# A change to a kernel

A Trainium2 kernel in Tile. Each change is traced through the code before it is run; then its result is given, and at the end why.

## The inputs

From the reference program:

~~~python
D_MODEL = 1024
BATCH = 1
SEQ = 2048
DEPTH = 1
DEC_BATCH = 1
DEC_SEQ = 2048
PAST_LEN = 128
N_MEM = 256
HEAD_DIM = 64
D_HYENA = 512
D_CONF = 256
D_XATTN = 256
N_XHEADS = D_XATTN // HEAD_DIM
D_MIX = D_HYENA + D_CONF + D_XATTN
SHORT_K = 3
CONF_K = 31
FILT_BANDS = 16
FILT_EMB = 1 + 2 * FILT_BANDS
FILT_HIDDEN = 64
DECAY_TARGET = 1e-2
FAST_DECAY_PCT = 0.3
SLOW_DECAY_PCT = 1.5
EPS = 1e-6
P_HY_U = 3 * D_HYENA
P_HY_G = D_HYENA
P_CF_GLU = 2 * D_CONF
P_CF_G = D_CONF
P_XA_Q = D_XATTN
P_XA_G = D_XATTN
D_IN = P_HY_U + P_HY_G + P_CF_GLU + P_CF_G + P_XA_Q + P_XA_G
SPLITS = (P_HY_U,
          P_HY_U + P_HY_G,
          P_HY_U + P_HY_G + P_CF_GLU,
          P_HY_U + P_HY_G + P_CF_GLU + P_CF_G,
          P_HY_U + P_HY_G + P_CF_GLU + P_CF_G + P_XA_Q)
kernel_name = "hybrid_hyena_conformer_memattn_encoder"
_drawn_inputs = setup_inputs
def setup_inputs(seed: int = 0) -> dict:
    key = jax.random.key(seed)
    ks = iter(jax.random.split(key, 40))
    def nrm(shape, scale):
        return jax.random.normal(next(ks), shape, jnp.float32) * scale
    def gain(shape):
        return 1.0 + nrm(shape, 0.02)
    return {
        "x_prompt": nrm((BATCH, SEQ, D_MODEL), 1.0),
        "x_sample": nrm((DEC_BATCH, DEC_SEQ, D_MODEL), 1.0),
        "mem_prompt": nrm((BATCH, N_MEM, D_MODEL), 1.0),
        "mem_sample": nrm((DEC_BATCH, N_MEM, D_MODEL), 1.0),
        "norm_g": gain((DEPTH, D_MODEL)),
        "mem_norm_g": gain((DEPTH, D_MODEL)),
        "w_in": nrm((DEPTH, D_MODEL, D_IN), D_MODEL ** -0.5),
        "hy_short_w": nrm((DEPTH, SHORT_K, P_HY_U), SHORT_K ** -0.5),
        "hy_short_b": nrm((DEPTH, P_HY_U), 0.01),
        "hy_f_w1": nrm((DEPTH, FILT_EMB, FILT_HIDDEN), FILT_EMB ** -0.5),
        "hy_f_b1": nrm((DEPTH, FILT_HIDDEN), 0.1),
        "hy_f_fr1": 1.0 + nrm((DEPTH, FILT_HIDDEN), 0.05),
        "hy_f_w2": nrm((DEPTH, FILT_HIDDEN, FILT_HIDDEN), FILT_HIDDEN ** -0.5),
        "hy_f_b2": nrm((DEPTH, FILT_HIDDEN), 0.1),
        "hy_f_fr2": 1.0 + nrm((DEPTH, FILT_HIDDEN), 0.05),
        "hy_f_w3": nrm((DEPTH, FILT_HIDDEN, FILT_HIDDEN), FILT_HIDDEN ** -0.5),
        "hy_f_b3": nrm((DEPTH, FILT_HIDDEN), 0.1),
        "hy_f_fr3": 1.0 + nrm((DEPTH, FILT_HIDDEN), 0.05),
        "hy_f_w4": nrm((DEPTH, FILT_HIDDEN, 2 * D_HYENA), 0.03 * FILT_HIDDEN ** -0.5),
        "hy_skip": nrm((DEPTH, D_HYENA), 0.1),
        "cf_dw_w": nrm((DEPTH, CONF_K, D_CONF), CONF_K ** -0.5),
        "cf_dw_b": nrm((DEPTH, D_CONF), 0.01),
        "cf_ln_g": gain((DEPTH, D_CONF)),
        "cf_ln_b": nrm((DEPTH, D_CONF), 0.01),
        "xa_w_kv": nrm((DEPTH, D_MODEL, 2 * D_XATTN), D_MODEL ** -0.5),
        "w_out": nrm((DEPTH, D_MIX, D_MODEL), D_MIX ** -0.5),
        "final_g": gain((D_MODEL,)),
    }
def setup_inputs(seed=0):
    import zlib
    import numpy as np
    out = dict(_drawn_inputs(seed))
    spreads = {}
    factors = {'norm_g': 8.0,
     'mem_norm_g': 64.0,
     'hy_short_b': 25.333,
     'hy_f_b1': 3.551,
     'hy_f_fr1': 8.0,
     'hy_f_fr2': 8.0,
     'hy_f_fr3': 8.0,
     'cf_dw_b': 64.0,
     'cf_ln_g': 64.0,
     'cf_ln_b': 64.0,
     'final_g': 7.837}
    for name, (base, spread) in spreads.items():
        noise = np.random.default_rng([zlib.crc32(name.encode()), seed]).standard_normal(out[name].shape)
        drawn = base * np.exp(spread * noise) if base else spread * noise
        out[name] = __import__('jax').numpy.asarray(drawn.astype(out[name].dtype))
    for name, factor in factors.items():
        out[name] = (out[name] * factor).astype(out[name].dtype)
    return out
~~~

## The kernel

This version passes the check below. Parts that the changes do not touch are left out, as marked.

~~~python
import math
from collections import deque
from contextlib import ExitStack, contextmanager
import numpy as np
import concourse.bass as bass
import concourse.tile as tile
from concourse import mybir
from concourse._compat import with_exitstack
F32 = mybir.dt.float32
F32R = mybir.dt.float32r
BF16 = mybir.dt.bfloat16
AF = mybir.ActivationFunctionType
ALU = mybir.AluOpType
AX = mybir.AxisListType
P = 128
L = 2048
D = 1024
KC = D // P
NB = 4
TB = 512
EPS = 1e-6
CK = 31
CH = CK // 2
MAGIC = 12582912.0
C1, C2, C3 = 6.28125, 0.0019350051879882812, 3.0199159819e-07
PI_SAFE = 3.1415925
COL_X0, COL_X1, COL_V, COL_ZH = 0, 512, 1024, 1536
COL_CV, COL_CG, COL_ZC, COL_Q, COL_ZX = 2048, 2304, 2560, 2816, 3072
def _tables():
    f32 = np.float32
    n = np.arange(L, dtype=f32)
    t = (n / f32(L - 1)).astype(f32)
    step = (np.arange(16, dtype=f32) / f32(15)).astype(f32)
    bands = (f32(1e-4) * (f32(1) - step) + f32(15) * step).astype(f32)
    ang = ((f32(2.0 * math.pi / L) * bands)[None, :] * n[:, None]).astype(f32)
    z = np.concatenate([t[:, None], np.cos(ang), -np.sin(ang)], axis=1).astype(f32)
    lo, hi = math.log(1e-2) / 1.5, math.log(1e-2) / 0.3
    s = (np.arange(512, dtype=f32) / f32(511)).astype(f32)
    deltas = np.abs(f32(lo) * (f32(1) - s) + f32(hi) * s).astype(f32)
    n1 = np.arange(64)
    n2 = np.arange(64)
    m = 64 * n1[:, None] + n2[None, :]
    pos = np.where(m < L, m, (2 * L - m) % L)
    zt = np.zeros((66, 64, 32), f32)
    zt[:33] = z[pos[:32].T].transpose(2, 0, 1)
    zt[33:] = z[pos[32:].T].transpose(2, 0, 1)
    negt = -t[pos].reshape(64, 32, 2).transpose(2, 0, 1).reshape(128, 32)
    k1 = np.arange(64)
    phi = 2 * np.pi * ((m[:32, :, None] * k1[None, None, :]) % 4096) / 4096
    c, sn = np.cos(phi), np.sin(phi)
    t1 = np.zeros((2, 2, 32, 32, 2, 64))
    for q in range(2):
        cq, sq = c[:, q::2], sn[:, q::2]
        t1[q, 0, :, :, 0], t1[q, 0, :, :, 1] = cq, -sq
        t1[q, 1, :, :, 0], t1[q, 1, :, :, 1] = sq, cq
    t4 = np.zeros((2, 64, 64, 2, 32))
    ct, st = c.transpose(2, 1, 0) / 4096, sn.transpose(2, 1, 0) / 4096
    t4[0, :, :, 0], t4[1, :, :, 0] = ct, -st
    t4[0, :, :, 1], t4[1, :, :, 1] = st, ct
    kk = np.arange(32)
    ph = 2 * np.pi * ((m[:, :, None] * kk[None, None, :]) % 4096) / 4096
    tf = np.zeros((2, 64, 32, 2, 32))
    for q in range(2):
        tf[q, :, :, 0], tf[q, :, :, 1] = np.cos(ph)[:, q::2], -np.sin(ph)[:, q::2]
        tf[q, :, :, 1, 0] = ((-1.0) ** n1)[:, None]
    psi = 2 * np.pi * ((n2[:, None] * n2[None, :]) % 64) / 64
    cp, sp = np.cos(psi), np.sin(psi)
    def s2(cc, ss):
        return np.block([[cc, -ss], [ss, cc]])
    def s3(cc, ss):
        return np.block([[cc, ss], [-ss, cc]])
    cpr, spr = cp[:, ::-1], sp[:, ::-1]
    kz = s2(cp, sp)
    kz[64:] = 0
    th = 2 * np.pi * n2[:, None] / 128
    kh = np.zeros((128, 128))
    kh[64:, :64] = np.cos(th) * cp - np.sin(th) * sp
    kh[64:, 64:] = -np.cos(th) * sp - np.sin(th) * cp
    fr = (4 * np.arange(16)[:, None, None] + np.arange(2)[None, :, None] + 2 * np.arange(2)).reshape(-1)
    fr = np.concatenate([fr, 64 + fr])
    sf = s2(cp, sp)[fr]
    kz, kh = kz[fr], kh[fr]
    stab = np.stack([s2(cp, sp), s2(cpr, spr), s3(cp.T, sp.T), s3(cpr.T, spr.T), kz, kh, sf], axis=1)
    out = {
        "zt": zt.reshape(66, L), "negt": negt, "delta": np.tile(deltas[None], (128, 1)),
        "t1": t1.reshape(128, 32, 128), "t4": t4.reshape(128, 64, 64), "tf": tf.reshape(128, 32, 64),
        "stab": stab, "ident": np.eye(128),
    }
    return {k: np.ascontiguousarray(v, dtype=f32) for k, v in out.items()}
@with_exitstack
def kernel_body(ctx: ExitStack, tc: tile.TileContext, a: dict):
    nc = tc.nc
    LEAD, PF = 8, 0
    NBT, F5, F2, ML, LP, HB = 6, 2, 3, 0, 1, 4
    PS = bass.MemoryType.PSUM
    xs = (a["x_prompt"], a["x_sample"])
    mems = (a["mem_prompt"], a["mem_sample"])
    outs = (a["y0"], a["y1"])
    dram = ctx.enter_context(tc.tile_pool(name="dram", bufs=1, space=bass.MemoryType.DRAM))
    HD = [[dram.tile([P, L + 2 * CH], F32, name=f"hd{g}{c}") for c in range(2)] for g in range(2)]
    SZ = [[dram.tile([P, L], F32, name=f"sz{g}{c}") for c in range(2)] for g in range(2)]
    QS = [[dram.tile([2, 64, 2, L], F32R, name=f"qs{g}{c}") for c in range(2)] for g in range(2)]
    ZX = [[dram.tile([P, L], F32, name=f"zx{g}{c}") for c in range(2)] for g in range(2)]
    KB = [dram.tile([P, 2048], F32R, name=f"kb{g}") for g in range(2)]
    VT = [dram.tile([P, 512], F32, name=f"vt{g}") for g in range(2)]
    YN = [[dram.tile([P, L], F32, name=f"yn{g}{c}") for c in range(2)] for g in range(2)]
    WS = [dram.tile([26, P, D], F32R, name=f"ws{j}") for j in range(2)]
    UU = dram.tile([4, P, 2 * L], F32, name="uu")
    GG = dram.tile([2, 4, P, L], F32, name="gg")
    XF = dram.tile([16, 257, 512], F32, name="xf")
    X1 = dram.tile([64, 129, 512], F32, name="x1d")
    AA = dram.tile([64, 129, 512], F32, name="aa")
    const = ctx.enter_context(tc.tile_pool(name="const", bufs=1))
    tiny = ctx.enter_context(tc.tile_pool(reuse_waits="tile", name="tiny", bufs=4))
    ident = const.tile([P, P], F32, name="ident")
    va = const.tile([P, 70], F32, name="va")
    vb = const.tile([P, 68], F32, name="vb")
    nc.gpsimd.dma_start(ident, a["ident"])
    nc.gpsimd.dma_start(va, a["va"])
    ones = const.tile([P, P], F32R, name="ones")
    one = const.tile([P, 1], F32, name="one")
    nc.gpsimd.memset(one, 1.0 / 256)
    nc.scalar.copy(ones, one.broadcast_to([P, P]))
    wf = const.tile([P, 384], F32, name="wf")
    dk = const.tile([P, TB + 32], F32, name="dk")
    eps = const.tile([P, 1], F32, name="eps")
    nc.gpsimd.memset(eps, EPS)
    mhalf = const.tile([P, 1], F32, name="mhalf")
    nc.gpsimd.memset(mhalf, -0.5)
    cnt = [0]
    def nm(s):
        cnt[0] += 1
        return f"{s}_{cnt[0]}"
    def psum(c, **tags):
        pools = {t: c.enter_context(tc.tile_pool(reuse_waits="tile", name=nm("ps" + t), bufs=b, space=PS)) for t, b in tags.items()}
        def mk(t):
            return lambda: pools[t].tile([P, TB], F32, tag=t, name=nm(t))
        return [mk(t) for t in tags]
    bgq, fq = deque(), deque()
    pace = {"block": 0, "credit": 0.0, "last": {id(bgq): -1, id(fq): -1}}
    @contextmanager
    def in_order(engines=(nc.tensor, nc.scalar)):
        first = len(nc.cur_bb.bb.instructions)
        yield
        code = list(nc.cur_bb.bb.instructions)
        for e in engines:
            last = next((x for x in reversed(code[:first]) if x.engine == e.engine), None)
            for x in code[first:]:
                if x.engine == e.engine:
                    if last is not None:
                        tc.add_manual_dep(x, last.name, mybir.DependencyInfo(
                            mybir.DependencyClass.NoSync, mybir.DependencyReason.DATA), reason="in_order")
                    last = x
    def background(us):
        pace["block"] += 1
        pace["credit"] = min(pace["credit"], us) + us
        chained = set()
        while pace["credit"] > 0:
            for q in (fq, bgq):
                if not q:
                    continue
                cost, chain, fn = q[0]
                if chain and (id(q) in chained or pace["last"][id(q)] == pace["block"]):
                    continue
                if chain:
                    chained.add(id(q))
                q.popleft()
                with in_order():
                    fn()
                pace["last"][id(q)] = pace["block"]
                pace["credit"] -= cost
                break
            else:
                break
    def drain(q):
        while q:
            q.popleft()[2]()
    def chans(d, g, n):
        return d[g, :, :, n * 64:(n + 2) * 64].rearrange("k c m -> c k m")
    def load_u(q, u, n):
        q.dma_start(u.rearrange("p k i t -> p k (i t)"), UU[:, :, n * P:(n + 2) * P].rearrange("k c t -> c k t"))
    def trans_u(tp, u, i):
        for k in range(4):
            nc.tensor.transpose(tp[:, k * P:(k + 1) * P], u[:, k, i], ident)
    def times_t1(px, th, tl, uh, ul):
        for j, (w, u) in enumerate(((th, uh), (tl, uh), (th, ul))):
            for s in range(2):
                r = slice(64 * s, 64 * s + 64)
                nc.tensor.matmul(px[s], w[r, :], u[r, :], start=j == 0, stop=j == 2)
    def split(hi, lo, src, sub_eng=None):
        nc.scalar.copy(hi, src)
        (sub_eng or nc.gpsimd).tensor_tensor(lo, src, hi.bitcast(F32), op=ALU.subtract)
    def rstd_of(src, junk):
        ss = tiny.tile([P, 1], F32, tag="ss", name=nm("ss"))
        nc.scalar.activation(junk, src, AF.Square, accum_out=ss)
        nc.vector.tensor_scalar(ss, ss, 1.0 / D, EPS, op0=ALU.mult, op1=ALU.add)
        nc.gpsimd.tensor_tensor(ss, ss, mhalf, op=ALU.pow)
        return ss
    with ExitStack() as c1:
        pj, tr, ms = psum(c1, pj=2, tr=2, ms=4)
        xtp = c1.enter_context(tc.tile_pool(reuse_waits="tile", name="xtp", bufs=4))
        bigp = c1.enter_context(tc.tile_pool(reuse_waits="tile", name="bigp", bufs=3))
        wp = c1.enter_context(tc.tile_pool(reuse_waits="tile", name="wp", bufs=4))
        smp = c1.enter_context(tc.tile_pool(reuse_waits="tile", name="smp", bufs=6))
        bgp = c1.enter_context(tc.tile_pool(reuse_waits="tile", name="bgp", bufs=2))
        def big(n=2048, dt=F32):
            return bigp.tile([P, n], dt, tag="big", name=nm("big"))
        def sm(n=TB, dt=F32):
            return smp.tile([P, n], dt, tag="sm", name=nm("sm"))
        def bt(n=TB, dt=F32):
            return bgp.tile([P, n], dt, tag="bg", name=nm("bg"), bufs=NBT)
        def ft(n=TB):
            return bgp.tile([P, n], F32, tag=f"f{n}", name=nm("f"), bufs=F5 if n == TB else F2)
        def cf_background(g):
            def start(st, b, c):
                hb = bt(TB + 2 * CH)
                nc.sync.dma_start(hb, HD[g][c][:, b * TB:b * TB + TB + 2 * CH])
                acc = bt()
                nc.gpsimd.tensor_scalar(acc, hb[:, 0:TB], vb[:, c:c + 1], vb[:, 62 + c:63 + c],
                                        op0=ALU.mult, op1=ALU.add)
                st["h", c], st["a", c], st["q", c] = hb, acc, hb[:, 0:TB]
            def tap(st, c, k):
                nc.vector.scalar_tensor_tensor(
                    st["a", c], st["h", c][:, k:k + TB], vb[:, 2 * k + c:2 * k + c + 1], st["a", c],
                    op0=ALU.mult, op1=ALU.add)
            def total(st, b):
                nc.gpsimd.tensor_tensor(st["q", 0], st["a", 0], st["a", 1], op=ALU.add)
            def mean(st):
                mp = ms()
                nc.tensor.matmul(mp, ones.bitcast(F32), st["q", 0], start=True, stop=True)
                return mp
            def center(st, b):
                mp = mean(st)
                for c in range(2):
                    nc.vector.tensor_tensor(st["a", c], st["a", c], mp, op=ALU.subtract)
            def squares(st, b):
                for c in range(2):
                    nc.scalar.activation(st["q", c], st["a", c], AF.Square)
                nc.gpsimd.tensor_tensor(st["q", 0], st["q", 0], st["q", 1], op=ALU.add)
            def var(st, b):
                vp = mean(st)
                nc.scalar.activation(st["q", 0], vp, AF.Sqrt, bias=eps)
                nc.vector.reciprocal(st["q", 0], st["q", 0])
                for c in range(2):
                    nc.gpsimd.tensor_tensor(st["a", c], st["a", c], st["q", 0], op=ALU.mult)
            def outp(st, b):
                for c in range(2):
                    z, acc = st["q", 1 - c], st["a", c]
                    nc.sync.dma_start(z, SZ[g][c][:, b * TB:(b + 1) * TB])
                    nc.scalar.activation(acc, acc, AF.Silu, bias=vb[:, 66 + c:67 + c], scale=vb[:, 64 + c:65 + c])
                    nc.gpsimd.tensor_tensor(acc, acc, z, op=ALU.mult)
                    nc.sync.dma_start(YN[g][c][:, b * TB:(b + 1) * TB], acc)
            def half(st, b, c):
                yield 0.0, False, lambda: start(st, b, c)
                for k in range(1, CK):
                    yield 0.9, False, lambda k=k: tap(st, c, k)
            sts, chain = [{} for _ in range(NB + 1)], []
            for b in range(NB + 1):
                first = list(half(sts[b], b, 0)) if b < NB else []
                n = -(-len(first) // 8)
                for i in range(8):
                    bgq.extend(chain[i:i + 1])
                    bgq.extend(first[i * n:(i + 1) * n])
                if b < NB:
                    bgq.extend(half(sts[b], b, 1))
                chain = [(us, True, lambda f=f, b=b: f and f(sts[b], b)) for us, f in (
                    (0.0, total), (0.0, None), (1.4, center), (0.0, None), (0.0, squares), (0.0, None), (3.4, var), (0.0, outp))]
        def filter_background():
            fb = big(2048, F32R)
            w4h, w4l, h2h, h2l = (fb[:, i * TB:(i + 1) * TB] for i in range(4))
            def start():
                raw = ft()
                nc.sync.dma_start(raw, a["wf"][:, 384:896])
                split(w4h, w4l, raw)
                nc.sync.dma_start(wf, a["wf"][:, 0:384])
                nc.sync.dma_start(dk[:, 0:TB], a["delta"])
                nc.sync.dma_start(dk[:, TB:TB + 32], a["negt"])
                for t in (h2h, h2l):
                    nc.scalar.activation(t, dk[:, 0:TB], AF.Copy, scale=0.0)
            fw = (wf[0:66, 0:128], wf[:, 128:256], wf[:, 256:384])
            W = 256
            def mlp(st, b, ly):
                if ly == 0:
                    st["h"] = ft(W)
                    nc.sync.dma_start(st["h"][0:66, :], a["zt"][:, b * W:(b + 1) * W])
                h, rows = st["h"], 66 if ly == 0 else P
                ps = ms()
                nc.tensor.matmul(ps[:, 0:W], fw[ly], h[0:rows, :], start=True, stop=True)
                y = ft(W)
                nc.vector.tensor_scalar(y, ps[:, 0:W], va[:, 64 + 2 * ly:65 + 2 * ly], va[:, 65 + 2 * ly:66 + 2 * ly],
                                        op0=ALU.add, op1=ALU.mult)
                k = h
                nc.gpsimd.tensor_scalar(k, y, 1.0 / (2 * math.pi), MAGIC, op0=ALU.mult, op1=ALU.add)
                nc.gpsimd.tensor_scalar(k, k, -MAGIC, 1.0, op0=ALU.add, op1=ALU.mult)
                for cst in (C1, C2, C3):
                    nc.vector.scalar_tensor_tensor(y, k, -cst, y, op0=ALU.mult, op1=ALU.add)
                nc.gpsimd.tensor_scalar(y, y, PI_SAFE, -PI_SAFE, op0=ALU.min, op1=ALU.max)
                st["h"] = y
            def sine(st, ly):
                y = st["h"]
                nc.scalar.activation(y, y, AF.Sin)
                if ly == 2:
                    for q in range(2):
                        r = slice(q * 64, (q + 1) * 64)
                        hv = [t.rearrange("p (n j) -> p n j", j=64)[r, :, q * 32:(q + 1) * 32] for t in (h2h, h2l)]
                        split(hv[0], hv[1], y[r, :].rearrange("p (n j) -> p n j", n=8))
# ... lines 307 to 325 left out
            def spec(b, n):
                n2p = b * 4 + n
                px, f, tf = (ms(), ms()), (tfs.pop(("fl", n2p - 1)), tfs.pop(("fl", n2p))), tfs.pop(n2p // 2)
                for h in range(2):
                    for q in range(2):
                        r, o = slice(64 * q, 64 * q + 64), slice(64 * h, 64 * h + 64)
                        nc.tensor.matmul(px[q][o, :], tf[r, o], f[h][r, :], start=True, stop=True)
                for q in range(2):
                    nc.scalar.copy(f[q], px[q])
                    nc.sync.dma_start(XF[n2p // 2, q * P:(q + 1) * P, :], f[q])
            fq.append((0.0, False, start))
            st = {}
            def step(b, i):
                if b >= 0 and i % 3 < 2:
                    taps(b, i // 3 * 2 + i % 3)
                if b >= 0 and i % 3 == 2:
                    spec(b, i // 3 * 2 + 1)
                if b < 7:
                    (sine if i % 2 else mlp)(st, *((i // 2,) if i % 2 else (b + 1, i // 2)))
            for b in range(-1, 8):
                for i in range(6):
                    us = (0.9 if b >= 0 and i % 3 < 2 else 0.0) + (1.8 if b < 7 and i % 2 == 0 else 0.0)
                    fq.append((us, True, lambda b=b, i=i: step(b, i)))
        xt = {}
        def normed(xb, src, rows_, g0):
            sq, ss = [], tiny.tile([P, 2], F32, tag="ss2", name=nm("ss"))
            acc = tiny.tile([P, 4], F32, tag="ss4", name=nm("acc"))
# ... lines 353 to 369 left out
        rs1 = const.tile([P, 16], F32, name="rs1")
        def squares_background():
            st = {}
            def rows_in(i):
                st[i] = big().rearrange("p (j d) -> p j d", j=2)
                nc.sync.dma_start(st[i], xs[1][0, i * 256:(i + 1) * 256, :].rearrange("(j p) d -> p j d", p=P))
            def rstd(i):
                t, ss = st.pop(i), rs1[:, 2 * i:2 * i + 2]
                for j in range(2):
                    nc.scalar.activation(t[:, j, :], t[:, j, :], AF.Square, accum_out=ss[:, j:j + 1])
                nc.vector.tensor_scalar(ss, ss, 1.0 / D / 65536, EPS / 65536, op0=ALU.mult, op1=ALU.add)
                nc.gpsimd.tensor_tensor(ss, ss, mhalf.broadcast_to([P, 2]), op=ALU.pow)
            for i in range(8):
                fq.append((0.0, True, lambda i=i: rows_in(i)))
                fq.append((0.2, True, lambda i=i: rstd(i)))
        def normed_known(xb, src, i):
            for k in range(0, KC, 4):
                nc.sync.dma_start(xb[:, k:k + 4, :], src[:, k:k + 4, :])
            dg, r = bt(), ms()[:, 0:256]
            for t in range(2):
                dt = dg[:, t * P:(t + 1) * P]
                nc.vector.tensor_scalar(dt, ident, rs1[:, 2 * i + t:2 * i + t + 1], None, op0=ALU.mult)
                nc.tensor.matmul(r[:, t * P:(t + 1) * P], ones.bitcast(F32), dt, start=True, stop=True)
            for k in range(KC):
                nc.vector.scalar_tensor_tensor(xb[:, k, :], xb[:, k, :], va[:, k:k + 1], r,
                                               op0=ALU.mult, op1=ALU.mult)
        def load_x(g, tb, mid=None):
            xn = []
            for h in range(2):
                if h and mid:
                    mid()
                xn.append(big().rearrange("p (k t) -> p k t", k=KC))
                if g:
                    normed_known(xn[h], a["xt"][g, tb, h], 2 * tb + h)
                else:
                    normed(xn[h], a["xt"][g, tb, h], xs[g][0, tb * TB + h * 256:tb * TB + (h + 1) * 256, :], 0)
            return xn
        def build_xt(tb, xn):
            xh = xtp.tile([P, KC, TB], F32R, tag="xh", name=nm("xh"))
            xl = xtp.tile([P, KC, TB], F32R, tag="xl", name=nm("xl"))
            for h in range(2):
                hs = slice(h * 256, (h + 1) * 256)
                for k in range(0, KC, 4):
                    ks = slice(k, k + 4)
                    nc.scalar.copy(xh[:, ks, hs], xn[h][:, ks, :])
                    (nc.gpsimd if k < LP else nc.vector).tensor_tensor(
                        xl[:, ks, hs], xn[h][:, ks, :], xh[:, ks, hs].bitcast(F32), op=ALU.subtract)
            xt[tb] = (xh, xl)
        def load_w(g, col, first=False):
            r, raws = [], []
            for h in range(2):
                if g == 0:
                    raws.append(sm())
                    nc.sync.dma_start(raws[h], a["win"][col // P, :, h * TB:(h + 1) * TB])
            if not first and g == 0:
                yield
            for h in range(2):
                hs = slice(h * TB, (h + 1) * TB)
                hi = wp.tile([P, TB], F32R, tag="whi", name=nm("whi"))
                lo = wp.tile([P, TB], F32R, tag="wlo", name=nm("wlo"))
                if g == 0:
                    split(hi, lo, raws[h], sub_eng=nc.vector if first and h else None)
                for t, d in ((hi, WS[0]), (lo, WS[1])):
                    t, d = t.bitcast(F32), d[col // P, :, hs].bitcast(F32)
                    nc.sync.dma_start(*((d, t) if g == 0 else (t, d)))
                r.append((hi, lo))
            yield r
        def proj(w, tb, n=TB):
            ps = pj()
            xh, xl = xt[tb]
            for t0 in range(0, TB, n):
                ts_ = slice(t0, t0 + n)
                for k in range(KC):
                    hi, lo = (t[:, (k % 4) * P:(k % 4 + 1) * P] for t in w[k // 4])
                    nc.tensor.matmul(ps[:, ts_], hi, xh[:, k, ts_], start=k == 0, stop=False)
                    nc.tensor.matmul(ps[:, ts_], hi, xl[:, k, ts_], start=False, stop=False)
                    nc.tensor.matmul(ps[:, ts_], lo, xh[:, k, ts_], start=False, stop=k == KC - 1)
            return ps
        LAG = 64
# ... lines 449 to 468 left out
        def scatter(pm, tok, n):
            return pm.rearrange("p (b a) -> p a b", a=32)[:, tok // 64:(tok + n) // 64, :]
        def rows(ap):
            return ap.rearrange("p (a b) -> p a b", b=64)
        def perm_out(pm, dst, ch, g):
            nc.sync.dma_start(dst[g, ch], pm)
        def gate(u, tb, cv):
            out, o, e = cv
            v = scatter(u, tb * TB - LAG + o, e - o)
            nc.gpsimd.tensor_tensor(v, v, out, op=ALU.mult)
        def hy_u(g, i):
            st = {}
            def x1(tb, ps):
                if tb == 0:
                    st["u"] = big()
                hy_conv(st, ps, 4 + i, tb, st["u"])
            def v(tb, ps):
                gate(st["u"], tb, hy_conv(st, ps, 8 + i, tb))
                if tb == NB - 1:
                    nc.scalar.dma_start(UU[i].rearrange("c (n g t) -> c n g t", g=2, t=32)[:, :, g, :],
                                        st["u"].rearrange("p (n t) -> p n t", t=32))
            return [(COL_X1 + i * P, x1), (COL_V + i * P, v)]
        def hy_g(g, i):
            st = {}
            def z(tb, ps):
                if tb == 0:
                    st["u"] = big()
                nc.scalar.activation(scatter(st["u"], tb * TB, TB), rows(ps), AF.Silu)
            def x0(tb, ps):
                gate(st["u"], tb, hy_conv(st, ps, i, tb))
                if tb == NB - 1:
                    perm_out(st["u"], GG, i, g)
            return [(COL_ZH + i * P, z), (COL_X0 + i * P, x0)]
        def cf(g, i, small):
            st = {}
            def gt(tb, ps):
                if tb == 0:
                    zt = sm(CH)
                    nc.gpsimd.memset(zt, 0.0)
                    nc.sync.dma_start(HD[g][i][:, 0:CH], zt)
                    nc.sync.dma_start(HD[g][i][:, L + CH:L + 2 * CH], zt)
                    if not small:
                        st["s"] = big()
                st[tb] = sm() if small else st["s"][:, tb * TB:(tb + 1) * TB]
                nc.scalar.activation(st[tb], ps, AF.Sigmoid)
            def cv(tb, ps):
                nc.vector.tensor_tensor(st[tb], ps, st[tb], op=ALU.mult)
                if small:
                    nc.sync.dma_start(HD[g][i][:, CH + tb * TB:CH + (tb + 1) * TB], st[tb])
                elif tb % 2:
                    ds_ = slice((tb - 1) * TB, (tb + 1) * TB)
                    nc.sync.dma_start(HD[g][i][:, CH + (tb - 1) * TB:CH + (tb + 1) * TB], st["s"][:, ds_])
            return [(COL_CG + i * P, gt), (COL_CV + i * P, cv)]
        def silu_out(dst, col):
            def f(tb, ps):
                z = sm()
                nc.scalar.activation(z, ps, AF.Silu)
                nc.sync.dma_start(dst[:, tb * TB:(tb + 1) * TB], z)
            return (col, f)
        def xa_q(g, i):
            def f(tb, ps):
                qh, ql = sm(TB, F32R), sm(TB, F32R)
                nc.scalar.activation(qh, ps, AF.Copy, scale=0.125)
                nc.vector.scalar_tensor_tensor(ql, ps, 0.125, qh.bitcast(F32), op0=ALU.mult, op1=ALU.subtract)
                for j, q in enumerate((qh, ql)):
                    for h in range(2):
                        nc.sync.dma_start(QS[g][i][j, :, h, tb * TB:(tb + 1) * TB].bitcast(F32),
                                          q[64 * h:64 * h + 64, :].bitcast(F32))
            return (COL_Q + i * P, f)
        def kv_background():
            st = {}
            def norm(g):
                st["m", g] = big().rearrange("p (k t) -> p k t", k=KC)
                normed(st["m", g], a["mt"][g], mems[g][0], 8)
                st["p", g] = ms(), ms()
            def fetch(k):
                st["r", k] = sm()
                nc.sync.dma_start(st["r", k], a["xa_w_kv"][0, k * P:(k + 1) * P, :])
            def parts(k):
                wh, wl = bt(TB, F32R), bt(TB, F32R)
                split(wh, wl, st["r", k])
                st["w", k] = wh, wl
                for g in range(2):
                    m = sm(TB, F32R)
                    mh, ml = m[:, 0:256], m[:, 256:512]
                    split(mh, ml, st["m", g][:, k, :], sub_eng=nc.vector)
                    st["s", k, g] = mh, ml
            def accum(k):
                wh, wl = st["w", k]
                for g in range(2):
                    mh, ml = st["s", k, g]
                    for s, ps in enumerate(st["p", g]):
                        ss = slice(s * P, (s + 1) * P)
                        for j, (m_, w_) in enumerate(((mh, wh), (mh, wl), (ml, wh))):
                            nc.tensor.matmul(ps, m_[:, ss], w_, start=k == 0 and j == 0, stop=k == KC - 1 and j == 2)
            def store(g):
                kv = bt()
                vt = bt()
                vv = vt.rearrange("p (i m c) -> p i m c", i=2, m=2)
                for s, ps in enumerate(st["p", g]):
                    ss = slice(s * 256, (s + 1) * 256)
                    nc.scalar.copy(kv[:, ss], ps[:, 0:256])
                    nc.vector.tensor_copy(vv[:, :, s, :], ps[:, 256:512].rearrange("p (i c) -> p i c", i=2))
                nc.sync.dma_start(VT[g], vt)
                st["kv", g] = kv
            def keys(g):
                kv, pk = st["kv", g], tr()
                for i in range(2):
                    for s in range(2):
                        nc.tensor.transpose(pk[:, i * 256 + s * P:i * 256 + (s + 1) * P],
                                            kv[:, s * 256 + i * P:s * 256 + (i + 1) * P], ident)
                kt = big(2048, F32R)
                kb = kt.rearrange("p (h q m) -> p h q m", h=4, q=2)
                for h in range(4):
                    r = slice(64 * (h % 2), 64 * (h % 2) + 64)
                    ro = slice(64 - 64 * (h % 2), 128 - 64 * (h % 2))
                    src = pk[r, (h // 2) * 256:(h // 2 + 1) * 256]
                    nc.scalar.copy(kb[r, h, 0, :], src)
                    nc.scalar.copy(kb[ro, h, 0, :], src)
                    nc.vector.tensor_tensor(kb[0:64, h, 1, :], src, kb[r, h, 0, :].bitcast(F32), op=ALU.subtract)
                    nc.gpsimd.memset(kb[64:128, h, 1, :].bitcast(F32), 0.0)
                nc.sync.dma_start(KB[g].bitcast(F32), kt.bitcast(F32))
            bgq.append((4.5, True, lambda: norm(0)))
            bgq.append((4.5, True, lambda: (norm(1), fetch(0))))
            for k in range(KC + 1):
                def step(k=k):
                    if k:
                        accum(k - 1)
                    if k < KC:
                        parts(k)
                    if k < KC - 1:
                        fetch(k + 1)
                bgq.append((1.3, True, step))
            bgq.append((2.0, True, lambda: store(0)))
            bgq.append((2.0, True, lambda: (keys(0), store(1))))
            bgq.append((2.0, True, lambda: keys(1)))
        def a_background(n0):
            st = {}
            def load():
                ut = big()
                st["u"] = ut[:, 0:1024].rearrange("p (k i t) -> p k i t", k=4, i=2)
                st["t"] = ut[:, 1024:1280]
                load_u(nc.sync, st["u"], n0)
                nc.sync.dma_start(st["t"].rearrange("p (n c) -> p n c", n=2), a["t1"][:, n0:n0 + 2, :])
            def factors():
                tt = big(512, F32R)
                st["h"], st["l"] = tt[:, 0:256], tt[:, 256:512]
                split(st["h"], st["l"], st["t"])
            def trans(i):
                tp = tr()
                trans_u(tp, st["u"], i)
                st["uh"], st["ul"] = bt(TB, F32R), bt(TB, F32R)
                split(st["uh"], st["ul"], tp, sub_eng=nc.vector)
            def mult(i):
                ss = slice(i * P, (i + 1) * P)
                px = ms(), ms()
                times_t1(px, st["h"][:, ss], st["l"][:, ss], st["uh"], st["ul"])
                for s in range(2):
                    xo = sm()
                    (nc.scalar.copy if s else nc.vector.tensor_copy)(xo, px[s])
                    nc.sync.dma_start(X1[2 * (n0 + i) + s, 0:128, :], xo)
            fq.append((0.0, True, load))
            fq.append((0.7, True, lambda: (factors(), trans(0))))
            fq.append((1.4, True, lambda: (mult(0), trans(1))))
            fq.append((0.7, True, lambda: mult(1)))
        QUEUE = {(0, 0): [kv_background], (0, 7): [squares_background], (0, 4): [lambda: cf_background(0)], (1, 0): [filter_background],
                 (1, 4): [lambda: cf_background(1)],
                 (1, 21): [lambda n=n: a_background(n) for n in range(0, LEAD, 2)]}
        OWN = {COL_X0: 2.2, COL_X1: 2.2, COL_V: 2.2, COL_CV: 0.8, COL_Q: 0.8}
        def own(col):
            base = max(c for c in (COL_X0, COL_X1, COL_V, COL_ZH, COL_CV, COL_CG, COL_ZC, COL_Q, COL_ZX) if c <= col)
            return OWN.get(base, 0.1)
        seq = []
        for g in range(2):
            ch = [cf(g, 0, g == 0)] if g == 0 else [[c] for c in cf(g, 0, False)]
            ch += [[c] for c in cf(g, 1, False)]
            ch += [[silu_out(SZ[g][i], COL_ZC + i * P)] for i in range(2)]
            ch += [[c] for i in range(4) for c in hy_u(g, i)]
            ch += [[c] for i in range(4) for c in hy_g(g, i)]
            xa = [c for i in range(2) for c in (silu_out(ZX[g][i], COL_ZX + i * P), xa_q(g, i))]
            ch += [[xa[0]], [xa[1]], xa[2:4]] if g == 0 else [[c] for c in xa]
            seq += [(g, n, cs) for n, cs in enumerate(ch)]
        ready = {}
        def prefetch(idx):
            if idx < len(seq) and idx not in ready:
                parts = [load_w(seq[idx][0], col, idx == 0) for col, _ in seq[idx][2]]
                ready[idx] = parts, [next(p) for p in parts]
            elif idx in ready and ready[idx][1][0] is None:
                with in_order((nc.scalar,)):
                    ready[idx] = ready[idx][0], [next(p) for p in ready[idx][0]]
        xn = load_x(0, 0, lambda: prefetch(0))
        n = 0
        for idx, (g, n_, cs) in enumerate(seq):
            if n_ == 0:
                n = 0
            if True:
                first, last = idx == 0, g == 0 and (idx + 1 == len(seq) or seq[idx + 1][0] == 1)
                prefetch(idx)
                ws = ready.pop(idx)[1]
                if first:
                    nc.scalar.dma_start(vb, a["vb"])
                    build_xt(0, xn)
                    xn = load_x(0, 1)
                for tb in range(NB):
                    if first and tb > 0:
                        build_xt(tb, xn)
                        xn = load_x(0, tb + 1) if tb < NB - 1 else None
                    for w, (_, f) in zip(ws, cs):
                        f(tb, proj(w, tb, 256 if first and tb < HB else TB))
                    if last:
                        build_xt(tb, xn)
                        xn = load_x(1, tb + 1) if tb < NB - 1 else None
                    else:
                        background(sum(5.4 - own(col) for col, _ in cs))
                    if tb == 2 and not last and g == 0 and idx + 2 < len(seq) and seq[idx + 2][0] == 1:
                        xn = load_x(1, 0)
                    if tb <= PF + 1:
                        prefetch(idx + 1)
                n += len(cs)
                for f in QUEUE.get((g, n - 1 if g else n - 2), ()):
                    f()
        drain(fq)
        drain(bgq)
    wop = ctx.enter_context(tc.tile_pool(reuse_waits="tile", name="wop", bufs=1))
    wo = [[wop.tile([P, D], F32R, name=f"wo{j}{k}") for k in range(KC)] for j in range(2)]
    woh, wol = wo
    ynp = wop.tile([P, 4, 2, L], F32, name="ynp")
    with ExitStack() as c2:
        ms, tr, pa, po_ = psum(c2, ms=2, tr=3, pa=2, po=1)
        sp = c2.enter_context(tc.tile_pool(reuse_waits="tile", name="sp2", bufs=2))
        def tl_(tag, bufs, n=TB, dt=F32):
            return sp.tile([P, n], dt, tag=tag, name=nm(tag), bufs=bufs)
        def t_in():
            return tl_("in", 8)
        def t_out():
            return tl_("o", 5)
        kvs = {}
        def load_kv(g):
            kt, vt = ((woh[0:2], woh[3]), (wol[0:2], wol[2]))[g]
            for i in range(2):
                nc.gpsimd.dma_start(kt[i], KB[g][:, i * 1024:(i + 1) * 1024])
            vt = vt.bitcast(F32)[:, 0:512]
            nc.gpsimd.dma_start(vt, VT[g])
            kvs[g] = ([t.rearrange("p (h q m) -> p h q m", h=2, q=2) for t in kt],
                      vt.rearrange("p (i m c) -> p i m c", i=2, m=2))
        qn = [0]
        def queries(g, i, tb):
            qt = (woh[2], wol[5])[qn[0] % 2]
            qn[0] += 1
            nc.gpsimd.dma_start(qt.rearrange("p (h t) -> p h t", h=2),
                                QS[g][i][:, :, :, tb * TB:(tb + 1) * TB].rearrange("q r h t -> (q r) h t"))
            return qt
        pn = [0]
        eps_ = [ynp[:, 0, 0, n * TB:(n + 1) * TB] for n in range(4)]
        pts = [ynp[:, r // 2, r % 2, h * 1024:(h + 1) * 1024].rearrange("p (k t) -> p k t", k=4)
               for r in (1, 2, 3) for h in range(2)]
        def attention(g, i, tb, qy):
            kb, vt = kvs[g]
            qt = qy
            y = t_out()
            nc.sync.dma_start(y, ZX[g][i][:, tb * TB:(tb + 1) * TB])
            o = po_()
            for u in range(2):
                pt = pts[pn[0] % 6]
                pn[0] += 1
                for t in range(2):
                    sc = ms()
                    for h in range(2):
                        q0 = h * TB + u * 256 + t * P
                        for j in range(2):
                            nc.tensor.matmul(sc[:, h * 256:(h + 1) * 256], qt[:, q0:q0 + P], kb[i][:, h, j, :],
                                             start=j == 0, stop=j == 1)
                    mx = tiny.tile([P, 2], F32, tag="mx", name=nm("mx"))
                    se = tiny.tile([P, 2], F32, tag="se", name=nm("se"))
                    nc.vector.tensor_reduce(mx, sc.rearrange("p (h m) -> p h m", h=2), axis=AX.X, op=ALU.max,
                                            negate=True)
                    e = eps_[2 * u + t]
                    for h in range(2):
                        nc.scalar.activation(e[:, h * 256:(h + 1) * 256], sc[:, h * 256:(h + 1) * 256], AF.Exp,
                                             bias=mx[:, h:h + 1], accum_out=se[:, h:h + 1])
                    nc.vector.reciprocal(se, se)
                    ev = e.rearrange("p (h m) -> p h m", h=2)
                    nc.gpsimd.tensor_tensor(ev, ev, se.unsqueeze(2).broadcast_to([P, 2, 256]), op=ALU.mult)
                    tp = tr()
                    for k in range(4):
                        nc.tensor.transpose(tp[:, k * P:(k + 1) * P], e[:, k * P:(k + 1) * P], ident)
                    tv = tp.rearrange("p (k t) -> p k t", k=4)
                    (nc.vector.tensor_copy if t else nc.scalar.copy)(pt[:, :, t * P:(t + 1) * P], tv)
                for m in range(2):
                    for h in range(2):
                        hs = slice(64 * h, 64 * h + 64)
                        nc.tensor.matmul(o[hs, u * 256:(u + 1) * 256], vt[:, i, m, hs], pt[:, 2 * h + m, :],
                                         start=m == 0, stop=m == 1)
            nc.vector.tensor_tensor(ynp[:, 2 + i, g, tb * TB:(tb + 1) * TB], o, y, op=ALU.mult)
            if (g, i, tb) == blocks[-1]:
                for c in range(2):
                    for gg in range(2):
                        nc.sync.dma_start(ynp[:, c, gg, :], YN[gg][c])
        ua = {}
        def a_load(n):
            q = nc.gpsimd if n < LEAD + 2 else nc.sync
            u4 = tl_("u4", 2, 1024).rearrange("p (k i t) -> p k i t", k=4, i=2)
            load_u(q, u4, n)
            t1 = tl_("t1", 2, 256)
            q.dma_start(t1.rearrange("p (n c) -> p n c", n=2), a["t1"][:, n:n + 2, :])
            ua[n // 2] = u4, t1
        def stage_a(n):
            if n % 2 == 0:
                a_load(n)
            u4, t1 = ua[n // 2]
            i = n % 2
            th, tl = tl_("th", 2, P, F32R), tl_("tl", 2, P, F32R)
            split(th, tl, t1[:, i * P:(i + 1) * P])
            tp = tr()
            trans_u(tp, u4, i)
            uh, ul = tl_("k0", 3, TB, F32R), tl_("k1", 3, TB, F32R)
            split(uh, ul, tp, sub_eng=nc.vector)
            px = pa(), pa()
            times_t1(px, th, tl, uh, ul)
            for s in range(2):
                xo = tl_("us", 4)
                (nc.scalar.copy if s else nc.vector.tensor_copy)(xo, px[s])
                nc.scalar.dma_start(X1[2 * n + s, 0:128, :], xo)
        def unit(x, t2, t3, kr, ki, op, out, e2):
            u = tr()
            nc.tensor.matmul(u, stab[:, t2, :], x, start=True, stop=True)
            us = tl_("us", 4)
            nc.scalar.copy(us[0:64, :], u[64:128, :])
            nc.scalar.copy(us[64:128, :], u[0:64, :])
            z = tl_("z", 4)
            nc.vector.tensor_tensor(z, u, kr, op=ALU.mult)
            e2.tensor_tensor(us, us, ki, op=ALU.mult)
            nc.gpsimd.tensor_tensor(z, z, us, op=op)
            o = pa()
            nc.tensor.matmul(o, stab[:, t3, :], z, start=True, stop=True)
            nc.scalar.copy(out, o)
        def spectrum(x, t):
            pk = ms()
            nc.tensor.matmul(pk, stab[:, t, :], x, start=True, stop=True)
            kr, ki = tl_("k0", 3), tl_("k1", 3)
            nc.vector.tensor_copy(kr[0:64, :], pk[0:64, :])
            nc.vector.tensor_copy(kr[64:128, :], pk[0:64, :])
            nc.scalar.activation(ki[0:64, :], pk[64:128, :], AF.Copy, scale=-1.0)
            nc.vector.tensor_copy(ki[64:128, :], pk[64:128, :])
            return kr, ki
        def wo_load(k):
            for h in range(2):
                raw, hs = t_in(), slice(h * TB, (h + 1) * TB)
                nc.sync.dma_start(raw, a["w_out"][0, k * P:(k + 1) * P, hs])
                split(woh[k][:, hs], wol[k][:, hs], raw)
        def fetch(d, k):
            x = t_in()
            for r in range(2):
                if d is XF:
                    src = d[:, 0:256, :].rearrange("n (q r k) c -> n q r k c", q=4, r=2)[:, :, r, k, :]
                else:
                    src = d[:, 64 * r + k, :]
                nc.sync.dma_start(x[64 * r:64 * r + 64, :], src)
            return x
        blocks = [(g, i, tb) for g in range(2) for i in range(2) for tb in range(NB)]
        def more_b(k):
            nonlocal nb
            for _ in range(k):
                if nb < 33:
                    stage_b(nb)
                    nb += 1
        def more_a(k):
            nonlocal na
            for _ in range(k):
                if na < 32:
                    stage_a(na)
                    na += 1
        stab = sp.tile([P, 7, P], F32, name="stab", bufs=1)
# ... lines 842 to 870 left out
    with ExitStack() as c3:
        ms, tr = psum(c3, ms=4, tr=4)
        sp = c3.enter_context(tc.tile_pool(reuse_waits="tile", name="sp3", bufs=2))
        fg = sp.tile([P, D], F32, name="fg", bufs=1)
        nc.sync.dma_start(fg, a["final_g"].rearrange("(o d) -> o d", o=1).broadcast_to([P, D]))
        ynv = ynp.rearrange("p c g (n1 n2) -> p (c g) n1 n2", n2=64)
        def tokens(x, g, n):
            return x[0, :, :].rearrange("(n1 n2) d -> n1 n2 d", n2=64)[:, 2 * n:2 * n + 2, :]
        g8 = None
        for n in range(32):
            i = n % 2
            if i == 0:
                g8 = sp.tile([P, 4, 2, P], F32, tag="g8", name=nm("g8"))
                for g in range(2):
                    nc.sync.dma_start(g8[:, :, g, :], chans(GG, g, n))
                t4 = sp.tile([P, 4, 64], F32, tag="t4", name=nm("t4"))
                nc.sync.dma_start(t4, a["t4"][:, 2 * n:2 * n + 4, :])
            at = sp.tile([P, 2, TB], F32, tag="at", name=nm("at"), bufs=3)
            for r in range(2):
                nc.sync.dma_start(at[64 * r:64 * r + 64, :, :], AA[:, 64 * r + 2 * n:64 * r + 2 * n + 2, :])
            xr = sp.tile([P, D], F32, tag="xr", name=nm("xr"), bufs=4)
# ... lines 892 to 896 left out
            ys = sp.tile([P, TB], F32, tag="ys", name=nm("ys"))
# ... lines 898 to 901 left out
            mf = sp.tile([P, TB], F32, tag="mf", name=nm("mf"))
# ... lines 903 to 907 left out
            mh = sp.tile([P, 8, P], F32R, tag="mh", name=nm("mh"))
            ml = sp.tile([P, 8, P], F32R, tag="ml", name=nm("ml"))
# ... lines 910 to 921 left out
            junk = sp.tile([P, D], BF16, tag="junk", name=nm("junk"))
# ... lines 923 to 927 left out
    def cols(v):
        return v.reshape(-1, P).T
    def twice(v):
        return np.concatenate([v.reshape(64, 1)] * 2, axis=0)
# ... lines 932 to 945 left out
_INS = ["x_prompt", "x_sample", "mem_prompt", "mem_sample", "hy_skip", "xa_w_kv", "w_out", "final_g"]
def kernel(**inputs):
# ... lines 948 to 951 left out
    for name, v in [(n, inputs[n]) for n in _INS] + list(_tables().items()) + list(_layout(inputs).items()):
        v = np.ascontiguousarray(v)
        arrays[f"in_{name}_dram"] = v
        aps[name] = nc.dram_tensor(f"in_{name}_dram", v.shape, mybir.dt.from_np(v.dtype), kind="ExternalInput").ap()
    for i in range(2):
        aps[f"y{i}"] = nc.dram_tensor(f"out_{i}_dram", (1, L, D), F32, kind="ExternalOutput").ap()
# ... lines 958 to 962 left out
~~~

## The check

Each version is built for the chip and then run in the instruction-level simulator with its race detector on. The run must end, and the outputs must be finite and agree with the reference within bounds. A version can fail by a data race, a semaphore race, a deadlock, NaN or inf, wrong values, a read of memory that it has not written, or a refusal by the build. The simulator fills memory that was never written with NaN and refuses most reads of bytes that still belong to an earlier tile. Tile gives a tile its slot at its first write; tiles of one tag take their slots in the order in which the code first writes them, while other ready work may be reordered; a deadlock over slots is found when the kernel is built.

## Change 1, to the kernel above

~~~diff
--- before.py
+++ after.py
@@ -153,7 +153,7 @@
                     last = x
     def background(us):
         pace["block"] += 1
-        pace["credit"] = min(pace["credit"], us) + us
+        pace["credit"] = min(pace["credit"], 0.0) + us
         chained = set()
         while pace["credit"] > 0:
             for q in (fq, bgq):
@@ -631,8 +631,8 @@
             fq.append((0.7, True, lambda: (factors(), trans(0))))
             fq.append((1.4, True, lambda: (mult(0), trans(1))))
             fq.append((0.7, True, lambda: mult(1)))
-        QUEUE = {(0, 0): [kv_background], (0, 7): [squares_background], (0, 4): [lambda: cf_background(0)], (1, 0): [filter_background],
-                 (1, 4): [lambda: cf_background(1)],
+        QUEUE = {(0, 0): [kv_background], (0, 7): [squares_background], (0, 4): [lambda: cf_background(0)], (0, 15): [filter_background],
+                 (1, 3): [lambda: cf_background(1)],
                  (1, 21): [lambda n=n: a_background(n) for n in range(0, LEAD, 2)]}
         OWN = {COL_X0: 2.2, COL_X1: 2.2, COL_V: 2.2, COL_CV: 0.8, COL_Q: 0.8}
         def own(col):
@@ -679,7 +679,7 @@
                         build_xt(tb, xn)
                         xn = load_x(1, tb + 1) if tb < NB - 1 else None
                     else:
-                        background(sum(5.4 - own(col) for col, _ in cs))
+                        background(sum(5.0 - own(col) for col, _ in cs))
                     if tb == 2 and not last and g == 0 and idx + 2 < len(seq) and seq[idx + 2][0] == 1:
                         xn = load_x(1, 0)
                     if tb <= PF + 1:
~~~

### Trace

1. The diff, in order.
 - `background`: carried credit becomes `min(credit, 0.0)`, so surplus is lost and debt kept.
 - `QUEUE`: `filter_background` moves (1,0)→(0,15), and `cf_background(1)` moves (1,4)→(1,3). Tags touched are "big", "f512", "f256", "ms" and the shared "bg" (`NBT` = 6).
 - The pace drops from 5.4 to 5.0 minus `own`.

2. Do the keys fire? In group 0, `n` reads 2 after idx 0, then rises by one per column; the lookup uses `n - 2`. Key (0,15) is n=17, the ZH column of `hy_g(0,1)`. Key (1,3) is n=4 in group 1, after `cf(1,1)`'s cv. Both fire.

3. Does `cf_background(1)` read unwritten DRAM? HD[1][0] and HD[1][1] are complete by n=4. SZ[1] is written in the next two columns, 8 calls. `outp` comes after 60 taps of 0.9 (54 us) plus seven chain items, at under 5 us a call. SZ is written first.

4. Is "big" (3 slots) exhausted? `fb` holds one slot, and `load_x(1, 0)` takes two. The last `hy_g` tile leaves by `perm_out` at n=22. Each later pair follows the `build_xt` reading the former pair. This fits. The omitted `taps` lines are not guessed at.

5. Tag "bg": who holds it? `start` takes `hb` and `acc` per channel, four tiles per b. `st["q", c]` is `hb[:, 0:TB]`, and `outp` uses both q's and both a's, so all four live until `outp`. The queue puts `total(b)` first, then `start(b+1, 0)`, and `outp(b)` only in the eighth segment. From `start(b+1,0)` to `outp(b)`, 4+2 = 6 tiles are live: every slot. `normed_known` asks for `dg = bt()`. Where does the pace stand at `load_x(1, 0)`?

6. The pace by hand. kv's 14 chained items end within the 16 calls of n=3..6. Call 1 is n=7. X1, V and X0 columns give 2.8, ZH and ZX 4.9, Q 4.2. A chained item needs a fresh block. Squares costs 0.2 on calls 14, 16, ..., 28.
 - b=0: 60 taps end at call 20; `total(0)` at 21, center 24, squares 28, var 31, `outp(0)` 34.
 - b=1: its second half ends at call 41; `total(1)` at 42, center at 44. Call 44 ends n=17, and the filter is queued.
 - `fq` is served first: 1.8 and 0 alternating, then 2.7, 0.9, 1.8, 0.9, 2.7, 0 per round. Var(1) falls at call 50, `outp(1)` at 52.
 - b=2: channel 1 starts at call 53. Taps left: 25 after 55, 19 after 57, 9 after 60, 4 after 63, 0 after 65.
 - Call 66 (n=23): credit 4.9, filter 1.8, then `total(2)`, `start(3, 0)` and three taps. Six tiles are now live.
 - Center(2) at call 68, the fourth segment's None at 70, its last taps at 71.

7. Call 71 is n=24, tb=2, whose entry is second to last of group 0, so `load_x(1, 0)` follows at once. `outp(2)` is still four chain items away (squares, None, var, outp). A few tenths of us of rounding cannot move that window, which spans about calls 66 to 79. So `dg` is a seventh "bg" tile.

8. Can later work free a slot first? Call 72 (tb=3) issues squares(2). The last entry of group 0 calls no `background`. None, var and outp of b=2 are therefore emitted in group 1, after `f(tb, proj(w, tb, ...))`. `var` calls `mean`, a TensorE matmul, and `in_order` adds a dependency on the last TensorE instruction before it, itself ordered by `in_order` behind a group 1 `proj` matmul. Even if reordering lets independent work overtake, that edge is fixed.

9. That `proj` reads `xt[tb]`, built by `build_xt` from `xn`. The `xn` values come from `normed_known` through `r`, whose matmul reads `dt`, a slice of `dg`. For tb=0 this is the blocked tile itself; for later tb the `dg` tiles are first written after it. Thus dg → slot → `outp(2)` → var's `mean` → `proj` of group 1 → `xt` → dg. The cycle closes.

10. Does the former placement disprove this? There the filter took no group 0 credit and calls gave 0.4 more, so `cf_background(0)` stood elsewhere at `load_x(1, 0)`. The window is a matter of phase, so no contradiction arises.

11. Weighing: the DRAM reads and the "big" slots close. The "bg" slots do not: six live tiles, a seventh requested, and the release pinned behind its consumer. No numeric or race fault precedes a cycle found at build. The forecast is a slot deadlock.

Verdict before the run: it deadlocks (chance of passing: 8 in 100).

### Result

The version deadlocked.

~~~text
DeadlockException: Deadlock detected!
Tile bg_633_4929 (needed by I-4931, InstTensorScalarPtr from kernel.py::391) is waiting for a slot of tag 'bg' of pool 'bgp' (bufs=6); all of that tag's slots are held by bg_425_3443, bg_426_3445, bg_485_3948, bg_486_3950, bg_583_4633, bg_584_4635.
Tile big_652_5090 (needed by I-5091, InstDMACopy from kernel.py::387) is waiting for a slot of tag 'big' of pool 'bigp' (bufs=3); all of that tag's slots are held by big_434_3526, big_632_4926, big_635_4943.
Tile whi_724_5641 (needed by I-5643, InstDMACopy from kernel.py::434) is waiting for a slot of tag 'whi' of pool 'wp' (bufs=4); all of that tag's slots are held by whi_658_5124, whi_660_5128, whi_701_5455, whi_703_5459.
Tile wlo_725_5642 (needed by I-5644, InstDMACopy from kernel.py::434) is waiting for a slot of tag 'wlo' of pool 'wp' (bufs=4); all of that tag's slots are held by wlo_659_5125, wlo_661_5129, wlo_702_5456, wlo_704_5460.
If the tiles on a line above must be live at the same time, raise bufs= for their tag or give some of them another tag.
  line 958, in kernel: with tile.TileContext(nc, schedule_with_timeline_sim=True) as tc:
~~~

## Trying a fix

Steps 5 and 7 to 9 found it. The message's bg_633 is `dg`, refused because the six listed `bg` tiles fill `NBT` = 6. The big, whi and wlo waits follow. `dg` lives only until its matmuls, so it fits the rotating `sm` tag.

~~~diff
--- before.py
+++ after.py
@@ -386,5 +386,5 @@
             for k in range(0, KC, 4):
                 nc.sync.dma_start(xb[:, k:k + 4, :], src[:, k:k + 4, :])
-            dg, r = bt(), ms()[:, 0:256]
+            dg, r = sm(), ms()[:, 0:256]
             for t in range(2):
                 dt = dg[:, t * P:(t + 1) * P]
~~~

`dg` no longer waits for `outp(2)`. At `load_x(1, 0)` the `sm` tag may hold two weight raws until the column ends, which leaves four of six slots for query tiles and `dg`, and no space is added. By hand count, cf group 1 passes its last six-tile window before `a_background` takes two `bg` tiles. The main risks are that count and the unprinted filter lines, which may hold `sm`, `ms` or `big` tiles. Chance of passing: 82 in 100.

The patched version passed the check.

The run confirms that moving `dg` to the `sm` tag removes the deadlock; it does not confirm the hand count for group 1, and the patched version was not run on a chip. What was said of the weight raws is wrong: the entry prefetched during n=24 is the pair of columns, so `load_w` takes four `sm` raws at tb 0, and the second `prefetch`, at tb 1, issues the `split` calls that read them, before `load_x(1, 0)`. What the filter lines left out hold cannot be checked here. The patch cures the fault and keeps every line of the change. It gives up `sm` room during `load_x`. `trans` in `a_background` still draws two `bg` tiles and rests on timing.

## Why change 1 failed

The message shows `dg` waiting for the six holders. Such a wait cannot end when the release of the holders depends on work that needs the waiting tile. `in_order` fixes that dependence, since `var` runs `mean` behind a group 1 `proj`. Before the change, timing protected `dg`: the filter took no group 0 credit, and at the 5.4 rate calls up to 71 grant 273.4, less 1.6 for squares, against 200.7 for `outp(2)`. So block 2 was likely done.

On a chip. The build stops while the instructions are being ordered, so no program exists and nothing reaches a chip.

The trace in hindsight. The forecast was right and its cause is the reported one. Steps 5 to 9 decided it, with step 7 placing `load_x(1, 0)` at call 71. Step 10 left the original kernel's phase uncounted and rested on an argument that phase matters. Step 4 set the left-out `taps` lines aside. The patched version keeps the changed phase and passes with only `dg` moved, which supports the `bg` request as the cause.

To carry over. When a change alters the credit or queue position of paced background work that shares a tag with foreground tiles, count the live tiles of that tag at each foreground request, and check whether `in_order` or another dependency ties their release behind that request's consumer.
